# A change to a kernel

A Trainium2 kernel in raw Bass. Each change is traced through the code before it is run; then its result is given, and at the end why.

## The inputs

From the reference program:

~~~python
D_MODEL = 1024
BATCH = 1
SEQ = 256
DEPTH = 2
DEC_BATCH = 8
DEC_SEQ = 4
PAST_LEN = 1024
PAGE_SIZE = 128
HEAD_DIM = 64
MIX_W = D_MODEL
CONV_CH = MIX_W // 4
CONV_WIDTH = 31
ATTN_GROUPS = ((128, 1), (512, 4), (2048, 16))
HEADS_PER_GROUP = (MIX_W - CONV_CH) // 2 // HEAD_DIM // len(ATTN_GROUPS)
ATTN_HEADS = HEADS_PER_GROUP * len(ATTN_GROUPS)
ATTN_W = ATTN_HEADS * HEAD_DIM
ATTN_SCALE = HEAD_DIM ** -0.5
RWKV_HEADS = (MIX_W - CONV_CH - ATTN_W) // HEAD_DIM
RWKV_W = RWKV_HEADS * HEAD_DIM
LORA_DECAY = 64
LORA_AAA = 64
LORA_GATE = 128
LNX_EPS = 64e-5
ROPE_THETA = 10000.0
MEM_TOKENS = 256
XATTN_HEADS = 4
XATTN_HEAD_DIM = D_MODEL // XATTN_HEADS
D_FF = 2816
NORM_EPS = 1e-6
A_COLS = 2 * CONV_CH
B_COLS = 3 * ATTN_W
C_COLS = 3 * RWKV_W + LORA_DECAY + LORA_AAA + LORA_GATE
IN_COLS = A_COLS + B_COLS + C_COLS
F32 = jnp.float32
kernel_name = 'hymba_conv_dilated_rwkv7_macaron_step'
~~~

The reference program's inputs, by name, type and shape:

~~~text
x_prompt: float32 [1, 256, 1024]
x_sample: float32 [8, 4, 1024]
cache_conv: float32 [2, 8, 30, 256]
cache_win1_k: float32 [2, 8, 128, 2, 64]
cache_win1_v: float32 [2, 8, 128, 2, 64]
cache_win2_k: float32 [2, 8, 512, 2, 64]
cache_win2_v: float32 [2, 8, 512, 2, 64]
cache_win3_k: float32 [2, 8, 1024, 2, 64]
cache_win3_v: float32 [2, 8, 1024, 2, 64]
state_shift: float32 [2, 8, 1408]
state_wkv: float32 [2, 8, 6, 64, 64]
cache_mem_k: float32 [2, 8, 256, 4, 256]
cache_mem_v: float32 [2, 8, 256, 4, 256]
mem_prompt: float32 [1, 256, 1024]
ffn1_norm: float32 [2, 1024]
ffn1_w_gate: float32 [2, 1024, 2816]
ffn1_w_up: float32 [2, 1024, 2816]
ffn1_w_down: float32 [2, 2816, 1024]
mix_norm: float32 [2, 1024]
w_in: float32 [2, 1024, 3072]
w_out: float32 [2, 1024, 1024]
conv_w: float32 [2, 31, 256]
conv_b: float32 [2, 256]
conv_ln_g: float32 [2, 256]
conv_ln_b: float32 [2, 256]
rwkv_shift_mix: float32 [2, 1408]
rwkv_w0: float32 [2, 384]
rwkv_w_up: float32 [2, 64, 384]
rwkv_a0: float32 [2, 384]
rwkv_a_up: float32 [2, 64, 384]
rwkv_g_up: float32 [2, 128, 384]
rwkv_k_k: float32 [2, 384]
rwkv_k_a: float32 [2, 384]
rwkv_r_k: float32 [2, 6, 64]
rwkv_lnx_g: float32 [2, 384]
rwkv_lnx_b: float32 [2, 384]
xattn_norm: float32 [2, 1024]
mem_norm: float32 [2, 1024]
xattn_w_q: float32 [2, 1024, 1024]
xattn_w_kv: float32 [2, 1024, 2048]
xattn_w_o: float32 [2, 1024, 1024]
ffn2_norm: float32 [2, 1024]
ffn2_w_gate: float32 [2, 1024, 2816]
ffn2_w_up: float32 [2, 1024, 2816]
ffn2_w_down: float32 [2, 2816, 1024]
final_norm: float32 [1024]
~~~

## The kernel

This version passes the check below. Parts that the changes do not touch are left out, as marked.

~~~python
from contextlib import ExitStack
import numpy as np
import concourse.bass as bass
from concourse import mybir
F32 = mybir.dt.float32
F32R = mybir.dt.float32r
ALU = mybir.AluOpType
ACT = mybir.ActivationFunctionType
AX_X = mybir.AxisListType.X
P = 128
DEPTH, D_MODEL, D_FF = 2, 1024, 2816
TP, DEC_BATCH, DEC_SEQ = 256, 8, 4
TS = DEC_BATCH * DEC_SEQ
T = TP + TS
PAST_LEN = 1024
MEM = 256
KT = D_MODEL // P
FT = D_FF // P
HD = 64
# ... lines 20 to 22 left out
G = len(GROUPS)
CACHED = tuple(min(w, PAST_LEN) for w, _ in GROUPS)
ATTN_SCALE, X_SCALE = HD ** -0.5, 256 ** -0.5
NORM_EPS, CONV_EPS, LNX_EPS = 1e-6, 1e-5, 64e-5
HALF_DECAY = 0.5 * float(np.exp(-0.5))
# ... lines 28 to 52 stand in the diff
REST = NSLAB - ROUNDS * NSLOT
ARENA = 23910
NSTORE = 9
PAR, NPAR = {}, 0
for _name, _n in (("ffn1", 8), ("mix", 8), ("xattn", 8), ("mem", 8), ("ffn2", 8), ("final", 8), ("conv_w", 2 * TAPS),
# ... lines 58 to 62 left out
CON, NCON = {}, 0
for _name, _n in (("ident", P), ("ones", P), ("heads", P), ("turn", P), ("cos", T), ("sin", T), ("mask", 2 * G * TP),
                  ("mask_s", G * (P + TS)), ("level1", 2 * P), ("levels", len(LEVELS) * P), ("strict", P), ("upper", P),
                  ("s_masks", 6 * TS), ("s_batch", DEC_BATCH), ("scan", J * T)):
    CON[_name] = NCON
    NCON += _n
def constants():
# ... lines 70 to 77 left out
    turn = np.zeros((P, P))
# ... lines 79 to 81 left out
    half = HD // 2
# ... lines 83 to 95 left out
    key = np.arange(P)
# ... lines 97 to 120 left out
class Line:
    def __init__(self, sem, known):
        self.sem, self.n, self.at, self.last = sem, 0, {}, None
        self.known, self.total = known if known else ({}, 1)
    def done(self, ins, name=None):
        if ins is not self.last:
            self.n += 1
            ins.then_inc(self.sem, 1)
            self.last = ins
        if name is not None:
            assert self.at.setdefault(name, self.n) == self.n, name
        return ins
# ... lines 133 to 136 left out
    def value(self, l, name):
        return l * self.total + (self.total + (self.known.get(name, 1) if self.known else 1))
# ... lines 139 to 142 left out
def program(nc, x_in, mem_in, stream, small, consts, conv_hist, wkv_in, copies, outs, known=None):
    (y_out, conv_out, kv_out, shift_out, wkv_p_out, wkv_s_out, memk_out, memv_out) = outs
    known = known or {}
    with ExitStack() as ctx:
        def sb(name, shape):
            return ctx.enter_context(nc.sbuf_tensor(name, shape, F32))
        def sem(name):
            return ctx.enter_context(nc.semaphore(name))
        bank = [ctx.enter_context(nc.psum_tensor(f"bank{i}", [P, 512], F32)) for i in range(8)]
# ... lines 152 to 158 left out
        h_lo, h_hi = split_at("h_lo", [P, KT, T], h_at), split_at("h_hi", [P, KT, T], h_at + KT * T * 4)
        w_hi = ctx.enter_context(nc.sbuf_tensor("w_hi", [P, NW, UNIT], F32R))
        w_lo = ctx.enter_context(nc.sbuf_tensor("w_lo", [P, NW, UNIT], F32R))
        par_all = sb("par_all", [P, DEPTH, NPAR])
# ... lines 163 to 169 stand in the diff
        def c(name, n, rows=P, at=0):
            return con[0:rows, CON[name] + at:CON[name] + at + n]
        ident, ones, heads = c("ident", P), c("ones", P), c("heads", P)
# ... lines 173 to 194 left out
        ox_hi, hm_hi = over("ox_hi", top[0], KT, T), over("hm_hi", top[0], KT, MEM)
        top[0] += KT * T
        ox_lo, hm_lo = over("ox_lo", top[0], KT, T), over("hm_lo", top[0], KT, MEM)
        hm = take(KT * T)[:, 0:KT * MEM].rearrange("p (a b) -> p a b", a=KT)
        kx = take(KT, MEM)
        vx = take(2, 4 * MEM)
        pxT = take(4, 2, TP)
        memx = pxT.rearrange("p a b c -> p (a b) c")
        px = take(10, MEM)
        qz = take(KT, DEC_BATCH, 32)
        pxsT = take(2, 2, P)
        oxs = take(2, D_MODEL)
        xstat = take(4, 10)
        top[0] = 0
        xs = take(NC_TILES, T)
        qkv = take(3 * G, T)
# ... lines 211 to 215 left out
        wend = take(J, 2 + DEC_BATCH)
        wmid1 = take(J, 1)
        mids = take(J, 2)
# ... lines 219 to 222 left out
        ld, cl, w_c, w_p, w_i = (take(J, T) for _ in range(5))
# ... lines 224 to 247 left out
        qbd = take(G, 64)
        ss = take(G * (P + TS))
        ssT, ssn = take(G, 64), take(G, 64)
# ... lines 251 to 256 left out
        def bt(ap):
            return ap.rearrange("p (b t) -> p b t", t=DEC_SEQ)
        tensor_done, vector_done, scalar_done = sem("tensor_done"), sem("vector_done"), sem("scalar_done")
# ... lines 260 to 265 stand in the diff
        stored = sem("stored")
        copied = sem("copied")
        TL, VL, SL, PL = (Line(s, known.get(n)) for s, n in ((tensor_done, "t"), (vector_done, "v"), (scalar_done, "s"),
                                                             (pool_done, "p")))
        store_known = known.get("stores", {})
        stores = {}
        block = ctx.enter_context(nc.Block())
        @block.sync
# ... lines 274 to 280 stand in the diff
                    held = n - NSLOT if n >= NSLOT else n + NSLOT * (ROUNDS - (n >= REST))
# ... lines 282 to 289 stand in the diff
        def _(pool):
            n_stores = [0]
            def store(dst, src, name):
                pool.dma_start(dst, src).then_inc(stored, 16)
# ... lines 294 to 297 left out
            for l in range(DEPTH):
# ... lines 299 to 305 left out
                def products(tap):
                    for ch in range(2):
                        w = par[:, PAR["conv_w"] + ch * TAPS + tap:PAR["conv_w"] + ch * TAPS + tap + 1]
                        bias = par[:, PAR["conv_b"] + ch:PAR["conv_b"] + ch + 1]
# ... lines 310 to 344 left out
                pool.wait_ge(scalar_done, SL.value(l, ("kx", KT - 1)))
                store(memk_out[l], kx, "memk")
                pool.wait_ge(scalar_done, SL.value(l, ("vx", 7)))
# ... lines 348 to 352 left out
        def landed(l, n):
            s = n % NSLOT
            per = ROUNDS + (s < REST)
            return slab_landed[s], l * (16 * per) + 16 * (n // NSLOT + 1)
        def raw_unit(u):
            n, half = SLAB_OF_UNIT[u]
            return slots[:, n % NSLOT, half * UNIT:(half + 1) * UNIT]
        def next_unit(u):
            return u + NW if all(not u < end <= u + NW for end in RUN_ENDS) else None
        def sample_out(a, half, hd):
            o = TP + half * TS // 2
            return a[:, 2 * hd:2 * hd + 2, o:o + TS // 2].rearrange("p a (b t) -> p a b t", t=DEC_SEQ)
        def head_columns(half, hd):
            a = bank[2 * half + hd // 2][:, (hd % 2) * 2 * P:(hd % 2 + 1) * 2 * P]
            return a.rearrange("p (a b c) -> p a b c", a=2, b=4)[:, :, :, 4 * hd:4 * hd + 4]
        def reached(l, line, name):
            return line.sem, line.value(l, name)
# ... lines 370 to 372 left out
        def _(pe):
# ... lines 374 to 376 left out
            for l in range(DEPTH):
                TL.begin_layer()
                free = [None] * 8
                def claim(b, released_by):
                    if free[b] is not None:
                        pe.wait_ge(*reached(l, *free[b]))
                    free[b] = released_by
                def arrived(n):
                    pe.wait_ge(*landed(l, n))
                    return slots[:, n % NSLOT, :]
                def split(u, k):
                    pe.wait_ge(vector_done, VL.value(l, ("lo", u)))
                    return tuple(w[:, u % NW, :].rearrange("p (k c) -> p k c", k=k) for w in (w_hi, w_lo))
                def mm3(out, lhs, rhs, start, stop):
                    mm(out, lhs[0], rhs[0], start=start, stop=False)
                    mm(out, lhs[0], rhs[1], start=False, stop=False)
                    return mm(out, lhs[1], rhs[0], start=False, stop=stop)
                def sum_squares(tag, n=T):
                    for k in range(KT):
# ... lines 396 to 398 left out
                        i = mm(bank[7][:, 0:n], ones, sq[:, k, 0:n], start=k == 0, stop=k == KT - 1)
# ... lines 400 to 406 stand in the diff
                        claim(ub, (VL, (tag, "hid", t)))
                        for b, o in ((gb, 0), (ub, 1)):
                            u = UNITS[tag] + 2 * t + o
                            hi, lo_ = split(u, KT)
                            for k in range(KT):
                                if t == 0 and o == 0:
                                    pe.wait_ge(vector_done, VL.value(l, (tag, "h_lo", k)))
# ... lines 414 to 417 left out
                    for q in range(2 * FT):
                        half, t = divmod(q, FT)
                        u = UNITS[tag] + 2 * FT + q // 2
                        if q % 2 == 0:
                            hi, lo_ = split(u, 2)
# ... lines 423 to 435 left out
                def columns(tag, first, tiles, src, src_name, banks, reader):
                    for t in tiles:
                        b = banks[t % len(banks)]
                        claim(b, reader(t))
                        hi, lo_ = split(first + t, KT)
                        for k in range(KT):
                            if t == 0:
                                pe.wait_ge(*reached(l, *src_name(k)))
                            i = mm3(bank[b][:, 0:src[0].shape[2]], (hi[:, k, :], lo_[:, k, :]), (src[0][:, k, :], src[1][:, k, :]),
                                    k == 0, k == KT - 1)
# ... lines 446 to 451 stand in the diff
                        return VL, ("glu", (t - 11) // 2)
                    return SL, ("in", t)
                def project(tiles):
                    columns("in", UNITS["in"], tiles, (h_hi, h_lo), lambda k: (VL, ("mix", "h_lo", k)), range(7), in_reader)
# ... lines 456 to 482 left out
                pe.wait_ge(vector_done, VL.value(l, "primed"))
# ... lines 484 to 686 left out
                def apply_probs(u):
# ... lines 688 to 697 left out
                    for g in range(G):
                        for kt in range(qt + 1):
                            pe.wait_ge(scalar_done, SL.value(l, ("pT", u, kt)))
# ... lines 701 to 704 left out
                for ct in range(3):
                    n, rows = (P, slice(ct * P, (ct + 1) * P)) if ct < 2 else (TS, slice(TP, T))
                    claim(4 + ct, (SL, ("vtok", ct)))
# ... lines 708 to 743 stand in the diff
                    i = nc.tensor.transpose(bank[2][0:64, o + P:o + P + TS], ssn[0:TS, g, :], ident[0:TS, 0:TS])
# ... lines 745 to 759 left out
                for g in range(G):
                    mm(bank[5][:, g * 64:(g + 1) * 64], vtok_s[0:TS, g, :], psn[0:TS, g, :], start=g == 0, stop=False,
                       skip_group_check=True)
                p5 = psT.rearrange("p g (b h t) -> p g b h t", b=DEC_BATCH, h=2)
# ... lines 764 to 770 stand in the diff
                    for t in range(DEC_SEQ):
                        mm(o5[:, 1, b_, :, t], vc[:, P * (1 + t):P * (2 + t)], p5[:, 1, b_, :, t], **kw)
                    for t in range(2):
# ... lines 774 to 802 stand in the diff
                        claim(hd, (SL, ("xexp", u + 1)))
                    for dt in range(2):
# ... lines 805 to 841 stand in the diff
                            claim(b, (SL, ("oxs", half, n)))
                        for kt in range(2):
# ... lines 844 to 861 stand in the diff
            l = DEPTH - 1
            for k in range(KT):
                pe.wait_ge(scalar_done, SL.value(l, ("final", "sq", k)))
                i = mm(bank[7][:, 0:T], ones, sq[:, k, :], start=k == 0, stop=k == KT - 1)
            TL.done(i, ("final", "ss"))
        @block.scalar
        def _(act):
            act.sem_inc(scalar_done, SL.total)
            act.wait_ge(start_landed, 48)
            fn = nc.scalar.activation
            for l in range(DEPTH):
                SL.begin_layer()
                def copy(out, in_, name=None):
                    return SL.done(nc.scalar.copy(out, in_), name)
                def split(u):
                    if u is None:
                        return
                    act.wait_ge(*landed(l, SLAB_OF_UNIT[u][0]))
                    if u >= NW:
                        act.wait_ge(tensor_done, TL.value(l, ("unit", u - NW)))
                    else:
                        held = max(v for v in range(NUNIT) if v % NW == u % NW)
                        act.wait_ge(tensor_done, TL.value_before(l, ("unit", held)))
                    copy(w_hi[:, u % NW, :], raw_unit(u), ("hi", u))
                def rms(tag, src, rs_, n, ready, between=lambda: None, hi=None):
                    for k in range(KT):
# ... lines 888 to 893 stand in the diff
                        for k in range(KT):
                            act.wait_ge(vector_done, VL.value(l, (tag, "h", k)))
                            copy(hi[:, k, 0:n], (h if hi is h_hi else hm)[:, k, 0:n], (tag, "h_hi", k))
                def ffn(tag, ready, between=lambda: None):
                    first = UNITS[tag]
# ... lines 899 to 912 left out
                rms("mix", x, rs, T, lambda k: act.wait_ge(vector_done, VL.value(l, ("ffn1", "x", k // 4))), hi=h_hi)
# ... lines 914 to 950 left out
                act.wait_ge(vector_done, VL.value(l, "centred"))
# ... lines 952 to 961 left out
                act.wait_ge(vector_done, VL.value(l, "primed"))
# ... lines 963 to 1010 left out
                def probs(u):
# ... lines 1012 to 1014 left out
                    SL.done(fn(sp_[:, qt, 0:n], sp_[:, qt, 0:n], ACT.Exp, scale=ATTN_SCALE, bias=astat[:, 1, u:u + 1],
                               accum_out=astat[:, 2, u:u + 1]), ("exp", u))
                for u in range(5):
                    if u < 4:
                        probs(u)
                    if u:
                        v = u - 1
                        hh, qt = divmod(v, 2)
                        for kt in range(qt + 1):
                            act.wait_ge(tensor_done, TL.value(l, ("pT", v, kt)))
                            copy(spT[:, v % 2, :, kt, :], bank[4 + kt][:, 0:G * P].rearrange("p (g c) -> p g c", g=G), ("pT", v, kt))
                        act.wait_ge(tensor_done, TL.value(l, ("attn", v)))
                        r_ = slice(hh * HD, (hh + 1) * HD)
# ... lines 1028 to 1036 stand in the diff
                act.wait_ge(tensor_done, TL.value(l, "psT"))
                copy(psT, bank[3][:, 0:G * 64].rearrange("p (g c) -> p g c", g=G), "psT")
# ... lines 1039 to 1055 left out
                for t in range(KT):
# ... lines 1057 to 1060 left out
                    copy(qz[:, t, :, 4 * (t // 2):4 * (t // 2) + 4], bt(bank[t % 7][:, TP:T]), ("qx", t))
                    split(next_unit(UNITS["q"] + t))
                act.wait_ge(mem_landed, 16 * l + 16)
# ... lines 1064 to 1099 stand in the diff
                            copy(sample_out(ox_hi, half, hd), head_columns(half, hd), ("oxs_hi", half, hd))
                def ready2(k):
                    split(next_unit(UNITS["o"] + k))
                    act.wait_ge(vector_done, VL.value(l, ("x_o", k)))
                    if k == 0:
                        act.wait_ge(stored, store_value(l, "memv"))
# ... lines 1106 to 1109 left out
        def _(dve):
            dve.sem_inc(vector_done, VL.total)
            dve.wait_ge(start_landed, 48)
            tt, ts, stt = nc.vector.tensor_tensor, nc.vector.tensor_scalar, nc.vector.scalar_tensor_tensor
            cp = nc.vector.tensor_copy
            for l in range(DEPTH):
                VL.begin_layer()
                def settle():
                    dve.wait_ge(vector_done, VL.so_far(l))
# ... lines 1119 to 1124 left out
                def split(u):
                    if u is not None:
                        dve.wait_ge(scalar_done, SL.value(l, ("hi", u)))
                        low(w_lo[:, u % NW, :], raw_unit(u), w_hi[:, u % NW, :], ("lo", u))
# ... lines 1129 to 1138 left out
                def ffn(tag):
                    first = UNITS[tag]
# ... lines 1141 to 1158 left out
                            D(stt(x[:, k, :], bank[4 + d if half == 0 else d][:, 0:T], 0.25, x[:, k, :], ALU.mult, ALU.add),
                              (tag, "x", half) if d == 3 else None)
# ... lines 1161 to 1166 stand in the diff
                D(cp(f_s[:, :, :, 0], par[:, PAR["state_shift"]:PAR["state_shift"] + NC_TILES * 8]
                     .rearrange("p (c b) -> p c b", b=DEC_BATCH)))
                D(nc.vector.memset(up[:, :, 0:HIST], 0.0))
                settle()
# ... lines 1171 to 1204 left out
                D(nc.vector.tensor_tensor_scan(fl(cl), c("scan", J * T), fl(ld), 0.0, ALU.mult, ALU.add))
                settle()
                for ct in range(2):
                    D(cp(mids[:, :, ct:ct + 1], cl[:, :, ct * P + 63:ct * P + 64]))
# ... lines 1209 to 1217 stand in the diff
                for j in range(J):
                    dve.wait_ge(scalar_done, SL.value(l, ("lora", 1, j)))
                D(ts(aa, aa, 0.5, 0.5, ALU.mult, ALU.add))
                settle()
# ... lines 1222 to 1241 left out
                D(tt(r_p, xs[:, C_R:C_R + J, :], w_c, ALU.mult))
                settle()
                D(tt(b_p, b_p, w_i, ALU.mult))
# ... lines 1245 to 1253 stand in the diff
                    return a.rearrange("p (j s) -> p j s", j=J)
                for ct in range(2):
                    for kind in range(5):
                        for hh in range(2):
                            src = j3(bank[(kind * 2 + hh) % 8][:, 0:J * P])
                            dve.wait_ge(tensor_done, TL.value(l, ("pair", ct, kind, hh)))
# ... lines 1260 to 1273 left out
                    for m in range(len(LEVELS)):
# ... lines 1275 to 1283 left out
                        if ct == 0:
                            dve.wait_ge(tensor_done, TL.value(l, ("turn", m)))
# ... lines 1286 to 1387 left out
                def unit(u):
# ... lines 1389 to 1420 left out
                D(nc.vector.memset(qz, 0.0), "qz_clear")
                normalise("xattn", x, h, rs, T, (h_hi, h_lo))
                for t in range(KT):
# ... lines 1424 to 1441 stand in the diff
                        ox_hi[:, 2 * d:2 * d + 2, 0:TP], ("ox_lo", d))
                for u in range(NW):
                    split(UNITS["o"] + u)
# ... lines 1445 to 1467 left out
    both = pack_columns(np.stack([gate, up], 2).reshape(D_MODEL, 2 * D_FF))
# ... lines 1469 to 1477 left out
def pack_layer(i, l):
    k, v = ([i[f"cache_win{g}_{n}"][l] for g in (1, 2, 3)] for n in "kv")
    B = DEC_BATCH
    def phases(a, dil):
        return a.reshape(B, a.shape[1] // dil, dil, 2, HD).transpose(0, 2, 1, 3, 4)[:, :4]
    kc = np.concatenate([a.reshape(B, -1, P) for a in (k[0], phases(k[1], 4), phases(k[2], 16))], 1)
    vc = np.concatenate([a.reshape(B, -1, P) for a in (v[0], phases(v[1], 4), phases(v[2], 16))], 1)
    kc = kc.transpose(0, 2, 1).reshape(B // 2, 2, P, 896).transpose(0, 2, 1, 3).reshape(B // 2, P, 1792)
    vc = vc.reshape(B // 2, 2, 7, P, P).transpose(0, 3, 1, 2, 4).reshape(B // 2, P, 1792)
    memk = i["cache_mem_k"][l].reshape(B, MEM, KT, P).transpose(0, 3, 2, 1).reshape(B, P, SLAB)
    memv = i["cache_mem_v"][l].reshape(B, 2, P, D_MODEL).transpose(0, 2, 1, 3).reshape(B, P, SLAB)
    parts = {"ffn1": pack_ffn(i, l, "ffn1"), "in": pack_columns(i["w_in"][l][:, in_order()]), "wink": pad(kc), "winv": pad(vc),
# ... lines 1490 to 1496 stand in the diff
        return v.reshape(-1, P).T
    lora = np.concatenate([np.concatenate([i["rwkv_w_up"][l], i["rwkv_a_up"][l]], 0), i["rwkv_g_up"][l]], 1)
    parts = [cols(i["ffn1_norm"][l]), cols(i["mix_norm"][l]), cols(i["xattn_norm"][l]), cols(i["mem_norm"][l]),
# ... lines 1500 to 1506 left out
    both = np.concatenate([xp.reshape(TP, D_MODEL), xs_.reshape(TS, D_MODEL)], 0)
# ... lines 1508 to 1532 left out
    copies = []
# ... lines 1534 to 1540 left out
def unpack(r):
    B, L = DEC_BATCH, DEPTH
    y = r["out_y"].transpose(2, 1, 0).reshape(T, D_MODEL)
    conv = r["out_conv"].transpose(0, 3, 2, 1).reshape(L, HIST + B * HIST, 256)
    kv = r["out_kv"].reshape(L, 2, HD, 2, G, T).transpose(3, 4, 0, 5, 1, 2)
# ... lines 1546 to 1562 left out
    memk = r["out_memk"].transpose(0, 3, 2, 1).reshape(L, 1, MEM, 4, 256)
    memv = r["out_memv"].transpose(0, 2, 1, 3).reshape(L, 1, MEM, 4, 256)
# ... lines 1565 to 1568 left out
    return tuple(np.ascontiguousarray(a) for a in out)
# ... lines 1570 to 1578 left out
~~~

## The check

Each version is built for the chip and then run in the instruction-level simulator with its race detector on. The run must end, and the outputs must be finite and agree with the reference within bounds. A version can fail by a data race, a semaphore race, a deadlock, NaN or inf, wrong values, a read of memory that it has not written, or a refusal by the build. The simulator fills memory that was never written with NaN and refuses most reads of bytes that still belong to an earlier tile.

## Change 1, to the kernel above

~~~diff
--- before.py
+++ after.py
@@ -28,25 +28,32 @@
 NEG = -1e30
 J = 3
 LEVELS = (2, 4, 8, 16, 32, 64)
+K_BANKS = (0, 1, 2, 3, 6, 7)
+V_BANKS = (6, 7, 6, 7, 0, 1, 2, 3)
 IN_CUT = (18, 20)
 C_LO, C_G, C_K, C_R, C_V = 0, 1, 2, 5, 8
 NC_TILES = 11
 IN_TILES = 24
 SLAB = 2048
 NSLOT = 4
+MEMK_EARLY = 6
 STAGES = (("ffn1", 33), ("in", 12), ("wink", 4), ("winv", 4), ("out", 4), ("q", 4), ("kv", 8),
           ("memk", 8), ("memv", 8), ("o", 4), ("ffn2", 33))
 UNIT = SLAB // 2
 NW = 3
 CACHES = ("wink", "winv", "memk", "memv")
-BASE, UNITS, NSLAB, NUNIT, UNIT_OF_SLAB = {}, {}, 0, 0, {}
-for _name, _n in STAGES:
-    BASE[_name], UNITS[_name] = NSLAB, NUNIT
+ORDER = [(_name, _i) for _name, _n in STAGES for _i in range(_n)]
+for _i in range(MEMK_EARLY):
+    ORDER.remove(("memk", _i))
+    ORDER.insert(ORDER.index(("kv", _i + 1)) + 1, ("memk", _i))
+SLAB_AT = {key: n for n, key in enumerate(ORDER)}
+NSLAB = len(ORDER)
+UNITS, NUNIT, UNIT_OF_SLAB = {}, 0, {}
+for _n, (_name, _i) in enumerate(ORDER):
     if _name not in CACHES:
-        for _s in range(_n):
-            UNIT_OF_SLAB[NSLAB + _s] = NUNIT + 2 * _s
-        NUNIT += 2 * _n
-    NSLAB += _n
+        UNITS.setdefault(_name, NUNIT)
+        UNIT_OF_SLAB[_n] = NUNIT
+        NUNIT += 2
 SLAB_OF_UNIT = {u + half: (n, half) for n, u in UNIT_OF_SLAB.items() for half in range(2)}
 RUN_ENDS = (UNITS["out"], UNITS["o"], NUNIT)
 ROUNDS = NSLAB // NSLOT
@@ -163,7 +170,7 @@
         con = sb("con", [P, NCON])
         rs = sb("rs", [P, T])
         halves = sb("halves", [P, 2 * J])[:]
-        tmp2 = sb("tmp2", [P, 8])
+        warm = sb("warm", [P, 1])[:]
         mem_rs = sb("mem_rs", [P, MEM])
         arena = sb("arena", [P, ARENA])
         arena_at = nc.sbuf_base - ARENA * 4
@@ -260,6 +267,7 @@
         pool_done = sem("pool_done")
         slab_landed = [sem(f"slab_landed{i}") for i in range(NSLOT)]
         start_landed = sem("start_landed")
+        con_landed = sem("con_landed")
         layer_landed = sem("layer_landed")
         wkv_landed = sem("wkv_landed")
         mem_landed = sem("mem_landed")
@@ -274,7 +282,8 @@
         def _(sp):
             sp.dma_start(x[:], x_in).then_inc(start_landed, 16)
             sp.dma_start(par_all[:], small).then_inc(start_landed, 16)
-            sp.dma_start(con[:], consts).then_inc(start_landed, 16)
+            first = CON["turn"]
+            sp.dma_start(con[:, 0:first], consts[:, 0:first]).then_inc(start_landed, 16)
             flat = stream.rearrange("l n p c -> (l n) p c")
             for l in range(DEPTH):
                 for n in range(NSLAB):
@@ -282,8 +291,10 @@
                     line, name = (VL, ("lo", UNIT_OF_SLAB[held] + 1)) if held in UNIT_OF_SLAB else (TL, ("slab", held))
                     sp.wait_ge(line.sem, line.value(l, name) if n >= NSLOT else line.value_before(l, name))
                     sp.dma_start(slots[:, n % NSLOT, :], stream[l, n]).then_inc(slab_landed[n % NSLOT], 16)
-                    if n in (40, 46, 52, 58, 64, 70):
-                        src, dst = copies[(n - 40) // 6]
+                    if l == 0 and n == NSLOT + 4:
+                        sp.dma_start(con[:, first:], consts[:, first:]).then_inc(con_landed, 16)
+                    if n % 5 == 4 and n // 5 < len(copies):
+                        src, dst = copies[n // 5]
                         sp.dma_start(dst[l], src[l]).then_inc(copied, 16)
             sp.wait_ge(copied, 16 * 6 * DEPTH)
         @block.gpsimd
@@ -400,7 +411,6 @@
                     TL.done(i, (tag, "ss"))
                 def ffn(tag):
                     sum_squares(tag)
-                    at = BASE[tag]
                     for t in range(FT):
                         gb, ub = (t % 2) * 2, (t % 2) * 2 + 1
                         claim(gb, (VL, (tag, "gated", t)))
@@ -446,6 +456,7 @@
                         TL.done(i, ("unit", first + t))
                         TL.done(i, (tag, "cols", t))
                 ffn("ffn1")
+                pe.wait_ge(con_landed, 16)
                 sum_squares("mix")
                 def in_reader(t):
                     if t in (11, 13):
@@ -708,36 +719,35 @@
                     for g in range(G):
                         i = nc.tensor.transpose(bank[4 + ct][0:n, g * P:(g + 1) * P], qkv[:, 2 * G + g, rows], ident)
                     TL.done(i, ("vtok", ct))
+                q5 = qbd[:, :, :].rearrange("p g (b h t) -> p g b h t", b=DEC_BATCH, h=2)
+                def cache_scores(pair):
+                    if pair == 0:
+                        claim(1, (SL, "sT"))
+                        pe.wait_ge(vector_done, VL.value(l, "qbd"))
+                    w = arrived(SLAB_AT["wink", pair])
+                    for b_ in (2 * pair, 2 * pair + 1):
+                        kc = w[:, (b_ % 2) * 896:(b_ % 2 + 1) * 896]
+                        o5 = bank[1][:, 0:G * 64].rearrange("p (g b h t) -> p g b h t", g=G, b=DEC_BATCH, h=2)
+                        mm(o5[:, 0, b_], kc[:, 0:P], q5[:, 0, b_], start=True, stop=True)
+                        for t in range(DEC_SEQ):
+                            mm(o5[:, 1, b_, :, t], kc[:, P * (1 + t):P * (2 + t)], q5[:, 1, b_, :, t], start=True, stop=True)
+                        for t in range(2):
+                            i = mm(o5[:, 2, b_, :, 2 * t:2 * t + 2], kc[:, P * (5 + t):P * (6 + t)], q5[:, 2, b_, :, 2 * t:2 * t + 2],
+                                   start=True, stop=True)
+                    TL.done(i, ("slab", SLAB_AT["wink", pair]))
+                    if pair == 3:
+                        for g in range(G):
+                            i = mm(bank[1][0:TS, (G + g) * 64:(G + g + 1) * 64], qkv[:, G + g, TP:T], qbd[:, g, :], start=True, stop=True)
+                        TL.done(i, "sT")
                 pe.wait_ge(vector_done, VL.value(l, "roped"))
                 for u in range(5):
                     if u < 4:
                         scores(u)
+                        cache_scores(u)
                     if u:
                         apply_probs(u - 1)
-                claim(0, (SL, "sT"))
-                claim(1, (SL, "sn"))
-                pe.wait_ge(vector_done, VL.value(l, "qbd"))
-                q5 = qbd[:, :, :].rearrange("p g (b h t) -> p g b h t", b=DEC_BATCH, h=2)
-                for b_ in range(DEC_BATCH):
-                    if b_ % 2 == 0:
-                        w = arrived(BASE["wink"] + b_ // 2)
-                    kc = w[:, (b_ % 2) * 896:(b_ % 2 + 1) * 896]
-                    o5 = bank[0][:, 0:G * 64].rearrange("p (g b h t) -> p g b h t", g=G, b=DEC_BATCH, h=2)
-                    mm(o5[:, 0, b_], kc[:, 0:P], q5[:, 0, b_], start=True, stop=True)
-                    for t in range(DEC_SEQ):
-                        mm(o5[:, 1, b_, :, t], kc[:, P * (1 + t):P * (2 + t)], q5[:, 1, b_, :, t], start=True, stop=True)
-                    for t in range(2):
-                        i = mm(o5[:, 2, b_, :, 2 * t:2 * t + 2], kc[:, P * (5 + t):P * (6 + t)], q5[:, 2, b_, :, 2 * t:2 * t + 2],
-                               start=True, stop=True)
-                    if b_ % 2:
-                        TL.done(i, ("slab", BASE["wink"] + b_ // 2))
-                TL.done(i, "sT")
-                for g in range(G):
-                    i = mm(bank[1][0:TS, g * 64:(g + 1) * 64], qkv[:, G + g, TP:T], qbd[:, g, :], start=True, stop=True)
-                TL.done(i, "sn")
                 claim(2, (VL, "s_scores"))
                 pe.wait_ge(scalar_done, SL.value(l, "sT"))
-                pe.wait_ge(scalar_done, SL.value(l, "sn"))
                 for g in range(G):
                     o = g * (P + TS)
                     nc.tensor.transpose(bank[2][0:64, o:o + P], ssT[:, g, :], ident)
@@ -764,7 +774,7 @@
                 o5 = bank[5][:, 0:G * 64].rearrange("p (g b h t) -> p g b h t", g=G, b=DEC_BATCH, h=2)
                 for b_ in range(DEC_BATCH):
                     if b_ % 2 == 0:
-                        w = arrived(BASE["winv"] + b_ // 2)
+                        w = arrived(SLAB_AT["winv", b_ // 2])
                     vc = w[:, (b_ % 2) * 896:(b_ % 2 + 1) * 896]
                     kw = dict(start=False, stop=True, skip_group_check=True)
                     mm(o5[:, 0, b_], vc[:, 0:P], p5[:, 0, b_], **kw)
@@ -774,29 +784,29 @@
                         i = mm(o5[:, 2, b_, :, 2 * t:2 * t + 2], vc[:, P * (5 + t):P * (6 + t)], p5[:, 2, b_, :, 2 * t:2 * t + 2],
                                **kw)
                     if b_ % 2:
-                        TL.done(i, ("slab", BASE["winv"] + b_ // 2))
+                        TL.done(i, ("slab", SLAB_AT["winv", b_ // 2]))
                 TL.done(i, "s_attn")
                 columns("out", UNITS["out"], range(KT), (h_hi, h_lo), lambda k: (VL, "attn_lo"), range(7), lambda t: (VL, ("x_out", t)))
                 sum_squares("xattn")
                 columns("q", UNITS["q"], range(KT), (h_hi, h_lo), lambda k: (VL, ("xattn", "h_lo", k)), range(7), lambda t: (SL, ("qx", t)))
                 sum_squares("mem", MEM)
-                columns("k", UNITS["kv"], range(KT), (hm_hi, hm_lo), lambda k: (VL, ("mem", "h_lo", k)), range(7), lambda t: (SL, ("kx", t)))
+                def sample_scores(b_):
+                    half, q4 = divmod(b_, 4)
+                    if q4 == 0:
+                        claim(4 + half, (SL, ("xexp", 8 + half)))
+                    w = arrived(SLAB_AT["memk", b_]).rearrange("p (d m) -> p d m", d=KT)
+                    for dt in range(KT):
+                        i = mm(bank[4 + half][q4 * 32:(q4 + 1) * 32, 0:MEM], qz[:, dt, b_, :], w[:, dt, :], start=dt == 0,
+                               stop=dt == KT - 1, skip_group_check=True)
+                    TL.done(i, ("slab", SLAB_AT["memk", b_]))
+                    if q4 == 3:
+                        TL.done(i, ("xs", 8 + half))
                 for n in range(4):
-                    for mt in range(2):
-                        claim((n * 2 + mt) % 7, (SL, ("vx", n * 2 + mt)))
-                    for half in range(2):
-                        u = UNITS["kv"] + KT + 2 * n + half
-                        hi, lo_ = split(u, KT // 2)
-                        for mt in range(2):
-                            for k4 in range(KT // 2):
-                                k, s_ = half * (KT // 2) + k4, slice(mt * P, (mt + 1) * P)
-                                i = mm3(bank[(n * 2 + mt) % 7][:, 0:256], (hm_hi[:, k, s_], hm_lo[:, k, s_]),
-                                        (hi[:, k4, :], lo_[:, k4, :]), k == 0, k == KT - 1)
-                            if mt:
-                                TL.done(i, ("unit", u))
-                            if half:
-                                TL.done(i, ("vx", n * 2 + mt))
-                pe.wait_ge(scalar_done, SL.value(l, ("vx", 7)))
+                    columns("k", UNITS["kv"], (2 * n, 2 * n + 1), (hm_hi, hm_lo), lambda k: (VL, ("mem", "h_lo", k)), K_BANKS,
+                            lambda t: (SL, ("kx", t)))
+                    if n:
+                        sample_scores(n - 1)
+                pe.wait_ge(scalar_done, SL.value(l, ("kx", KT - 1)))
                 for u in range(8):
                     hd, qt = divmod(u, 2)
                     if qt == 0:
@@ -805,37 +815,63 @@
                         i = mm(bank[hd][:, qt * MEM:(qt + 1) * MEM], qx[:, 2 * hd + dt, qt * P:(qt + 1) * P], kx[:, 2 * hd + dt, :],
                                start=dt == 0, stop=dt == 1)
                     TL.done(i, ("xs", u))
-                for b_ in range(DEC_BATCH):
-                    half, q4 = divmod(b_, 4)
-                    if q4 == 0:
-                        claim(4 + half, (SL, ("xexp", 8 + half)))
-                    w = arrived(BASE["memk"] + b_).rearrange("p (d m) -> p d m", d=KT)
-                    for dt in range(KT):
-                        i = mm(bank[4 + half][q4 * 32:(q4 + 1) * 32, 0:MEM], qz[:, dt, b_, :], w[:, dt, :], start=dt == 0,
-                               stop=dt == KT - 1, skip_group_check=True)
-                    TL.done(i, ("slab", BASE["memk"] + b_))
-                    if q4 == 3:
-                        TL.done(i, ("xs", 8 + half))
-                for u in range(10):
+                for n in range(4):
+                    for mt in range(2):
+                        claim(V_BANKS[n * 2 + mt], (SL, ("vx", n * 2 + mt)))
+                    for half in range(2):
+                        u = UNITS["kv"] + KT + 2 * n + half
+                        hi, lo_ = split(u, KT // 2)
+                        for mt in range(2):
+                            for k4 in range(KT // 2):
+                                k, s_ = half * (KT // 2) + k4, slice(mt * P, (mt + 1) * P)
+                                i = mm3(bank[V_BANKS[n * 2 + mt]][:, 0:256], (hm_hi[:, k, s_], hm_lo[:, k, s_]),
+                                        (hi[:, k4, :], lo_[:, k4, :]), k == 0, k == KT - 1)
+                            if mt:
+                                TL.done(i, ("unit", u))
+                            if half:
+                                TL.done(i, ("vx", n * 2 + mt))
+                    if n + 3 < MEMK_EARLY:
+                        sample_scores(n + 3)
+                for b_ in range(MEMK_EARLY, DEC_BATCH):
+                    sample_scores(b_)
+                def probs_T(u):
                     b = (6, 7)[u % 2]
                     claim(b, (SL, ("xpT", u)))
                     pe.wait_ge(vector_done, VL.value(l, ("xprobs", u)))
                     for kt in range(2):
                         i = nc.tensor.transpose(bank[b][:, kt * P:(kt + 1) * P], px[:, u, kt * P:(kt + 1) * P], ident)
                     TL.done(i, ("xpT", u))
+                def prompt_out(hd):
+                    claim(hd, (VL, ("ox_lo", hd)))
+                    pe.wait_ge(scalar_done, SL.value(l, ("xpT", 2 * hd + 1)))
+                    if hd == 0:
+                        pe.wait_ge(scalar_done, SL.value(l, ("vx", 7)))
+                    for dt in (2 * hd, 2 * hd + 1):
+                        for kt in range(2):
+                            i = mm(bank[hd][:, (dt % 2) * TP:(dt % 2 + 1) * TP], vx[:, kt, dt * P:(dt + 1) * P], pxT[:, hd, kt, :],
+                                   start=kt == 0, stop=kt == 1)
+                    TL.done(i, ("ox", hd))
+                for hd in range(4):
+                    probs_T(2 * hd)
+                    probs_T(2 * hd + 1)
+                    if hd:
+                        prompt_out(hd - 1)
+                probs_T(8)
+                prompt_out(3)
+                probs_T(9)
                 pe.wait_ge(scalar_done, SL.value(l, ("xpT", 9)))
-                for dt in range(8):
-                    b = (0, 1, 2, 3)[dt // 2]
-                    if dt % 2 == 0:
-                        claim(b, (VL, ("ox_lo", dt // 2)))
-                    for kt in range(2):
-                        i = mm(bank[b][:, (dt % 2) * TP:(dt % 2 + 1) * TP], vx[:, kt, dt * P:(dt + 1) * P], pxT[:, dt // 2, kt, :],
-                               start=kt == 0, stop=kt == 1)
-                    if dt % 2:
-                        TL.done(i, ("ox", dt // 2))
+                def channels_back(half):
+                    for n in range(2):
+                        b = 2 * half + n
+                        claim(b, (VL, ("oxs_lo", half, n)))
+                        pe.wait_ge(scalar_done, SL.value(l, ("oxs", half, n)))
+                        for d in range(4):
+                            dt = 4 * n + d
+                            i = nc.tensor.transpose(bank[b][:, d * P:(d + 1) * P], oxs[:, half, dt * P:(dt + 1) * P], ident)
+                        TL.done(i, ("oxsT", half, n))
                 for b_ in range(DEC_BATCH):
                     half, q4 = divmod(b_, 4)
-                    w = arrived(BASE["memv"] + b_).rearrange("p (k c) -> p k c", k=2)
+                    w = arrived(SLAB_AT["memv", b_]).rearrange("p (k c) -> p k c", k=2)
                     for n in range(2):
                         b = 4 + 2 * half + n
                         if q4 == 0:
@@ -844,18 +880,12 @@
                             i = mm(bank[b][q4 * 32:(q4 + 1) * 32, :], pxsT[:, kt, half, q4 * 32:(q4 + 1) * 32],
                                    w[:, kt, n * 512:(n + 1) * 512], start=kt == 0, stop=kt == 1, skip_group_check=True)
                         if n == 1:
-                            TL.done(i, ("slab", BASE["memv"] + b_))
+                            TL.done(i, ("slab", SLAB_AT["memv", b_]))
                         if q4 == 3:
                             TL.done(i, ("oxs", half, n))
-                for half in range(2):
-                    for n in range(2):
-                        b = 2 * half + n
-                        claim(b, (VL, ("oxs_lo", half, n)))
-                        pe.wait_ge(scalar_done, SL.value(l, ("oxs", half, n)))
-                        for d in range(4):
-                            dt = 4 * n + d
-                            i = nc.tensor.transpose(bank[b][:, d * P:(d + 1) * P], oxs[:, half, dt * P:(dt + 1) * P], ident)
-                        TL.done(i, ("oxsT", half, n))
+                    if b_ == 5:
+                        channels_back(0)
+                channels_back(1)
                 columns("o", UNITS["o"], range(KT), (ox_hi, ox_lo), lambda k: (VL, ("oxs_lo", 1, 1)),
                         (5, 6, 7, 0, 1, 2, 3), lambda t: (VL, ("x_o", t)))
                 ffn("ffn2")
@@ -888,6 +918,7 @@
                         ready(k)
                         SL.done(fn(sq[:, k, 0:n], src[:, k, 0:n], ACT.Square), (tag, "sq", k))
                     between()
+                    SL.done(fn(warm, con[:, CON["ones"]:CON["ones"] + 1], ACT.Sqrt))
                     act.wait_ge(tensor_done, TL.value(l, (tag, "ss")))
                     SL.done(fn(rs_[:, 0:n], bank[7][:, 0:n], ACT.Sqrt, bias=NORM_EPS, scale=1.0 / D_MODEL), (tag, "rms"))
                     if hi is not None:
@@ -1028,9 +1059,8 @@
                         copy(h[r_, 2:2 + G, qt * P:(qt + 1) * P], bank[6 + hh][r_, 0:G * P].rearrange("p (g c) -> p g c", g=G),
                              ("attn", v))
                 act.wait_ge(tensor_done, TL.value(l, "sT"))
-                copy(ssT, bank[0][:, 0:G * 64].rearrange("p (g c) -> p g c", g=G), "sT")
-                act.wait_ge(tensor_done, TL.value(l, "sn"))
-                copy(ssn[0:TS], bank[1][0:TS, 0:G * 64].rearrange("p (g c) -> p g c", g=G), "sn")
+                copy(ssT, bank[1][:, 0:G * 64].rearrange("p (g c) -> p g c", g=G))
+                copy(ssn[0:TS], bank[1][0:TS, G * 64:2 * G * 64].rearrange("p (g c) -> p g c", g=G), "sT")
                 act.wait_ge(vector_done, VL.value(l, ("nmax", 4)))
                 SL.done(fn(ss[0:64], ss[0:64], ACT.Exp, scale=ATTN_SCALE, bias=astat[0:64, 1, 4:5],
                            accum_out=astat[0:64, 2, 4:5]), ("exp", 4))
@@ -1064,36 +1094,45 @@
                 rms("mem", memx, mem_rs, MEM, lambda k: None, hi=hm_hi)
                 for t in range(KT):
                     act.wait_ge(tensor_done, TL.value(l, ("k", "cols", t)))
-                    copy(kx[:, t, :], bank[t % 7][:, 0:MEM], ("kx", t))
+                    copy(kx[:, t, :], bank[K_BANKS[t % 6]][:, 0:MEM], ("kx", t))
                     split(next_unit(UNITS["kv"] + t))
-                for n in range(4):
-                    split(next_unit(UNITS["kv"] + KT + 2 * n))
-                    for mt in range(2):
-                        m = 2 * n + mt
-                        act.wait_ge(tensor_done, TL.value(l, ("vx", m)))
-                        copy(vx[:, mt, n * 256:(n + 1) * 256], bank[m % 7][:, 0:256], ("vx", m))
-                    split(next_unit(UNITS["kv"] + KT + 2 * n + 1))
                 def xexp(u):
                     src = bank[u // 2][:, (u % 2) * MEM:(u % 2 + 1) * MEM] if u < 8 else bank[u - 4][:, 0:MEM]
                     act.wait_ge(vector_done, VL.value(l, ("xnmax", u)))
                     SL.done(fn(px[:, u, :], src, ACT.Exp, scale=X_SCALE, bias=xstat[:, 1, u:u + 1],
                                accum_out=xstat[:, 2, u:u + 1]), ("xexp", u))
-                for u in range(10):
-                    xexp(u)
-                for u in range(10):
+                for n in range(4):
+                    xexp(2 * n)
+                    split(next_unit(UNITS["kv"] + KT + 2 * n))
+                    xexp(2 * n + 1)
+                    for mt in range(2):
+                        m = 2 * n + mt
+                        act.wait_ge(tensor_done, TL.value(l, ("vx", m)))
+                        copy(vx[:, mt, n * 256:(n + 1) * 256], bank[V_BANKS[m]][:, 0:256], ("vx", m))
+                    split(next_unit(UNITS["kv"] + KT + 2 * n + 1))
+                xexp(8)
+                xexp(9)
+                def probs_T(u):
                     act.wait_ge(tensor_done, TL.value(l, ("xpT", u)))
                     out = pxT[:, u // 2, :, (u % 2) * P:(u % 2 + 1) * P] if u < 8 else pxsT[:, :, u - 8, :]
                     copy(out, bank[6 + u % 2][:, 0:2 * P].rearrange("p (k c) -> p k c", k=2), ("xpT", u))
-                for d in range(4):
-                    act.wait_ge(tensor_done, TL.value(l, ("ox", d)))
-                    copy(ox_hi[:, 2 * d:2 * d + 2, 0:TP], bank[d][:, :].rearrange("p (a c) -> p a c", a=2), ("ox", d))
+                def prompt_out(hd):
+                    act.wait_ge(tensor_done, TL.value(l, ("ox", hd)))
+                    copy(ox_hi[:, 2 * hd:2 * hd + 2, 0:TP], bank[hd][:, :].rearrange("p (a c) -> p a c", a=2), ("ox", hd))
+                for hd in range(4):
+                    probs_T(2 * hd)
+                    probs_T(2 * hd + 1)
+                    if hd:
+                        prompt_out(hd - 1)
+                probs_T(8)
+                probs_T(9)
+                prompt_out(3)
                 for u in range(NW):
                     split(UNITS["o"] + u)
                 for half in range(2):
                     for n in range(2):
                         act.wait_ge(tensor_done, TL.value(l, ("oxs", half, n)))
                         copy(oxs[:, half, n * 512:(n + 1) * 512], bank[4 + 2 * half + n][:, :], ("oxs", half, n))
-                for half in range(2):
                     for n in range(2):
                         act.wait_ge(tensor_done, TL.value(l, ("oxsT", half, n)))
                         for hd in (2 * n, 2 * n + 1):
@@ -1161,6 +1200,7 @@
                 for u in range(NW):
                     split(u)
                 ffn("ffn1")
+                dve.wait_ge(con_landed, 16)
                 D(ts(halves, par[:, PAR["w0"]:PAR["w0"] + 2 * J], 0.5, None, ALU.mult), "halves")
                 normalise("mix", x, h, rs, T, (h_hi, h_lo))
                 D(nc.vector.memset(f_p[:, :, 0:1], 0.0))
@@ -1209,9 +1249,9 @@
                 settle()
                 for ct in range(2):
                     for j in range(J):
-                        D(ts(cl[:, j, ct * P:(ct + 1) * P], cl[:, j, ct * P:(ct + 1) * P], mids[:, j, ct:ct + 1], None, ALU.subtract))
-                settle()
-                D(cp(tmp2[:, 0:1], mids[:, 0, 0:1]), "centred")
+                        D(ts(cl[:, j, ct * P:(ct + 1) * P], cl[:, j, ct * P:(ct + 1) * P], mids[:, j, ct:ct + 1], None, ALU.subtract),
+                          "centred" if (ct, j) == (1, J - 1) else None)
+                settle()
                 D(tt(ld, cl, ld, ALU.subtract), "before")
                 split(next_unit(UNITS["in"] + IN_CUT[0]))
                 split(next_unit(UNITS["in"] + IN_CUT[0] + 1))
@@ -1245,9 +1285,7 @@
                 dve.wait_ge(scalar_done, SL.value(l, "w_mid"))
                 D(tt(wend[:, :, 0:1], w_c[:, :, P - 1:P], wmid1, ALU.mult))
                 D(cp(wend[:, :, 1:2], w_c[:, :, TP - 1:TP]))
-                D(cp(wend[:, :, 2:], w_c[:, :, TP + DEC_SEQ - 1:T:DEC_SEQ]))
-                settle()
-                D(cp(tmp2[:, 0:1], mids[:, 0, 0:1]), "primed")
+                D(cp(wend[:, :, 2:], w_c[:, :, TP + DEC_SEQ - 1:T:DEC_SEQ]), "primed")
                 def b3(mask, n=J):
                     return mask.unsqueeze(1).to_broadcast([mask.shape[0], n, mask.shape[1]])
                 def j3(a):
@@ -1424,18 +1462,31 @@
                     split(next_unit(UNITS["q"] + t))
                 dve.wait_ge(mem_landed, 16 * l + 16)
                 normalise("mem", memx, hm, mem_rs, MEM, (hm_hi, hm_lo))
-                for t in range(2 * KT):
+                for t in range(KT):
                     split(next_unit(UNITS["kv"] + t))
-                for u in range(10):
+                def row_max(u):
                     src = bank[u // 2][:, (u % 2) * MEM:(u % 2 + 1) * MEM] if u < 8 else bank[u - 4][:, 0:MEM]
                     dve.wait_ge(tensor_done, TL.value(l, ("xs", u | 1 if u < 8 else u)))
                     D(nc.vector.tensor_reduce(xstat[:, 0, u:u + 1], src, AX_X, ALU.max))
                     settle()
                     D(ts(xstat[:, 1, u:u + 1], xstat[:, 0, u:u + 1], -X_SCALE, None, ALU.mult), ("xnmax", u))
+                def weigh(u):
                     dve.wait_ge(scalar_done, SL.value(l, ("xexp", u)))
                     D(nc.vector.reciprocal(xstat[:, 3, u:u + 1], xstat[:, 2, u:u + 1]))
                     settle()
                     D(ts(px[:, u, :], px[:, u, :], xstat[:, 3, u:u + 1], None, ALU.mult), ("xprobs", u))
+                row_max(0)
+                row_max(1)
+                for u in range(8):
+                    if u % 2 and u < 7:
+                        row_max(u + 1)
+                        row_max(u + 2)
+                    split(next_unit(UNITS["kv"] + KT + u))
+                    weigh(u)
+                row_max(8)
+                weigh(8)
+                row_max(9)
+                weigh(9)
                 for d in range(4):
                     dve.wait_ge(scalar_done, SL.value(l, ("ox", d)))
                     low(ox_lo[:, 2 * d:2 * d + 2, 0:TP], bank[d][:, :].rearrange("p (a c) -> p a c", a=2),
@@ -1490,7 +1541,7 @@
              "out": pack_columns(i["w_out"][l]), "q": pack_columns(i["xattn_w_q"][l]), "kv": np.concatenate([
                  pack_columns(i["xattn_w_kv"][l][:, :D_MODEL]), pack_columns(i["xattn_w_kv"][l][:, D_MODEL:], 256)], 0),
              "memk": memk, "memv": memv, "o": pack_columns(i["xattn_w_o"][l]), "ffn2": pack_ffn(i, l, "ffn2")}
-    return np.concatenate([parts[name] for name, _ in STAGES], 0)
+    return np.stack([parts[name][n] for name, n in ORDER])
 def pack_small(i, l):
     c0 = in_order()[:NC_TILES * P] - 1664
     def cols(v):
~~~

### Trace

1. The hunks in order.
   - Constants: `K_BANKS`, `V_BANKS`, `ORDER`, `SLAB_AT`; `BASE` removed.
   - `tmp2` becomes `warm`. `con_landed` is new, and the `con` load is split at `CON["turn"]`.
   - Copies issue at new slab numbers.
   - PE: `con_landed` wait; `cache_scores` interleaved and moved to bank 1; `winv` via `SLAB_AT`.
   - PE cross attention: K in banks 0,1,2,3,6,7, `sample_scores` in 4/5, V after the prompt scores, then `probs_T`, `prompt_out`, `channels_back`.
   - ACT: a `warm` Sqrt; `sT`/`sn` merged; cross-attention order changed.
   - DVE: `con_landed` wait; `centred` and `primed` put on real instructions; `row_max`/`weigh` split. Packing by `ORDER`.

2. Stream order. Each `memk i` with i below `MEMK_EARLY` goes after `kv i+1`. Counted from kv0, the positions are a0 kv0, a1 kv1, a2 mk0, a3 kv2, a4 mk1, a5 kv3, a6 mk2, a7 kv4, a8 mk3, a9 kv5, a10 mk4, a11 kv6, a12 mk5, a13 kv7, a14 mk6, a15 mk7, a16–a23 memv, a24 o0, a25 o1. Units are numbered over weight slabs only, so kv units stay 16 in a row. `pack_layer` stacks by the same `ORDER`. NSLAB stays 122.

3. Start loads. `start_landed` still gets 3×16 = 48. The rest of `con` issues at l=0, n=8. ident, ones and heads lie before `turn`. PE and DVE wait `con_landed` after ffn1, and the `warm` operand is in `ones`. Any other `con` reads by Pool or ACT would be in left-out lines. Copies issue at n = 4,9,14,19,24,29: six per layer, matching `16 * 6 * DEPTH`.

4. `cache_scores`. The four pairs run after `scores(0..3)`, and pair 3 adds columns 192:384 of bank 1, within 512. Every matmul is its own start/stop group on its own columns, so cleared written-bits harm no open sum. ACT copies both ranges, naming `sT` on the second; the count wait covers the first. Could `claim(1, (SL, "sT"))` trap a later `scores`, or could `qbd` come too late? The banks of `scores` and the line that makes `qbd` are left out; nothing printed shows a cycle.

5. `centred` now sits on the sixth subtract. Its value counts all earlier DVE increments, and `settle()` still precedes `tt(ld, cl, ...)`. `primed` sits on the last `wend` copy without a settle. PE waits `primed`, and the next printed DVE reads follow a wait for `("pair", ...)` from PE, so the earlier writes are complete by then.

6. K columns. t=0..7 take banks 0,1,2,3,6,7,0,1; ACT reads `K_BANKS[t % 6]`, the same. t=0 claims bank 0, held by q's t=7, hence waits `qx 7`; all `qz` writes are then complete before `sample_scores(0)`. Bank 7 at t=5: `mem` `h_lo` was waited at t=0, which follows `rms` reading bank 7.

7. Slots during K. ACT t=5 splits unit 8 (kv4, a7), needing a6 issued, so a2 released: `sample_scores(0)` runs after tiles 2,3. ACT t=7 splits unit 10 (kv5, a9), needing a8, so a4 released: `sample_scores(1)` runs after tiles 4,5. PE's tile 7 needs only unit 7 (a5). No cycle.

8. V, first trip. PE finishes all prompt scores, then claims banks 6,7 (`kx 4`, `kx 5`) and uses units 8,9, already split. ACT: `xexp(0)`, unit 11 after TL unit 8, `xexp(1)`, `vx 0,1`, unit 12. DVE has done `row_max(0)` and `row_max(1)` before waiting for `hi` 11. Unit 12 is kv6 (a11), needing a7 (`lo` 9) and a10, hence a6 (mk2), all released.

9. Middle and last trips. DVE at u=1 does `row_max(2)` and `(3)` before split 12, so `xexp(2)` can precede unit 13. Unit 14 (a13) needs a9 (`lo` 11) and a12, hence a8 (mk3, done after V n=0). At u=3 `row_max(4)` and `(5)` free `xexp(4)`, then unit 15 waits TL unit 12. PE for n=2 claims banks 0,1 by `xexp 1`, `xexp 3`, both before it on ACT. For n=3 it claims 2,3 by `xexp 5`, `xexp 7`; ACT does `xexp(7)` before `vx 6`. DVE's u=5..7 splits are `None` at the run end. mk6 and mk7 follow, then `row_max(8)`, `weigh(8)`, `row_max(9)`. It closes.

10. Do `row_max(1)` and `xexp(0)` touch one bank? `xexp(0)` needs only `xnmax 0`, then reads bank 0 columns 0:256, while DVE may be reading bank 0 columns 256:512. Formerly DVE waited `xexp 0` first. The Trainium skill's PSUM page says that reads by ScalarE and VectorE at once on a bank × quadrant collide on silicon. The columns differ and neither writes, so this is no data dependence; it fails only if the race detector counts read against read. It stays open.

11. Probabilities. PE's `probs_T(0)` and `(1)` claim banks 6,7 held by `vx 2,3`. PE order 0,1,2,3, out 0, … 8, out 3, 9 meets ACT order … 8, 9, out 3: PE's out 3 needs `xpT 7` and `vx 7`, both earlier on ACT. `ox_hi` overlays `hm_hi`, but ACT writes it after `("ox", 0)`, which follows every V matmul. `vx` is guarded by `vx 7`, `pxT` by `xpT 2*hd+1`, and `memx` in `pxT` was read before `xprobs`.

12. Tail. Before copying `oxs`, ACT splits o units 0..2, which need a24 and a25, hence memv4 and memv5 released. PE releases memv5 at `b_ == 5` and only then enters `channels_back(0)`, which waits `oxs`. This closes exactly. Banks 0,1 are claimed by `ox_lo 0,1`, 2,3 by `ox_lo 2,3`; ACT's half-by-half order matches PE's. Later DVE `oxs_lo` lines are left out.

13. `warm` is a [128,1] SBUF output with no reader; Sqrt of 1 is finite. It adds scalar counts, which `Line` numbers in order.

14. Weighing: every printed wait and slot chain closes, the tightest being memv5 before `channels_back(0)`. The riskiest new access is the paired `row_max` beside `xexp` in one bank: disjoint reads, with `claim` on `xexp 2*hd+1` holding PE's overwrite back. The unseen banks of `scores` are a smaller risk. A pass is expected, with the shared-bank reads as the main doubt.

Verdict before the run: it passes the check (chance of passing: 66 in 100).

### Result

The version failed with a data race.

~~~text
PsumBankConflict: PSUM bank conflict (core 0): Activation READ(bank0) and the earlier DVE READ(bank0) both use PSUM bank 0, partitions 0-31, and nothing orders them: the earlier instruction is DVE instruction #554 and engine Activation is only synchronized with DVE instructions through #553.
Prior Instruction I-18029 : DVE TensorReduce wait:S[tensor_done]>=720 out=[dt.float32@arena_set+22529:[[23910, 128], [1, 1]]] in=[dt.float32@bank0_set+256:[[512, 128], [1, 256]]] op=AluOpType.max axis=AxisListType.X  update:S[vector_done]++1
Current Instruction I-15163 : ACT Activation wait:S[vector_done]>=1334 out=[dt.float32@arena_set+15360:[[23910, 128], [1, 256]], dt.float32@arena_set+22548:[[23910, 128], [1, 1]]] in=[dt.float32@bank0_set:[[512, 128], [1, 256]], dt.float32@arena_set+22538:[[23910, 128], [1, 1]], 0.0625, 0] func=ActivationFunctionType.Exp  update:S[scalar_done]++1
~~~

## Trying a fix

Step 10 found it: the Prior Instruction, DVE #554, is `row_max(1)` on `bank0_set+256`; the Current Instruction is `xexp(0)`, whose `vector_done>=1334` (`xnmax 0`) covers only #553. Pairs 2/3, 4/5 and 6/7 repeat it. Each even `xexp` must wait for its odd partner's `xnmax`.

~~~diff
--- before.py
+++ after.py
@@ -1099,5 +1099,5 @@
                 def xexp(u):
                     src = bank[u // 2][:, (u % 2) * MEM:(u % 2 + 1) * MEM] if u < 8 else bank[u - 4][:, 0:MEM]
-                    act.wait_ge(vector_done, VL.value(l, ("xnmax", u)))
+                    act.wait_ge(vector_done, VL.value(l, ("xnmax", u | 1 if u < 8 else u)))
                     SL.done(fn(px[:, u, :], src, ACT.Exp, scale=X_SCALE, bias=xstat[:, 1, u:u + 1],
                                accum_out=xstat[:, 2, u:u + 1]), ("xexp", u))
~~~

Both `row_max` calls on a bank now finish before ACT reads it. DVE issues each pair together, before the split or `weigh` that waits for ACT, so the longer wait closes no cycle. Units 8 and 9 use separate banks and keep their waits. No count or space changes. The remaining risk is a second fault in the reordered tail or in layer 1, partly resting on left-out `oxs_lo` lines. Chance of passing: 82 in 100.

The patched version passed the check.

The pass confirms that ordering both `row_max` calls before the even `xexp` cures the conflict and that nothing behind it fails; it was not run on a chip. The overlap inside a bank is given up. "Each even `xexp` must wait" is stronger than the message supports: a DVE wait for `xexp(0)` before `row_max(1)` would also order that pair. The four-pair cure was tested only as one patch.

## Why change 1 failed

The rule comes from the message and from the Trainium skill's PSUM page: two engines on one bank and quadrant must be ordered, reads included, whatever the columns. Before the change, DVE's `SL.value(l, ("xexp", u))` wait stood in the same loop body, ahead of the next unit's reduce.

A chip would be harmed too where the reads overlap in time: the page measured `PSUM_COLLISION` and wrong data for such reads. This kernel on a chip: not run.

The trace in hindsight. Step 10 found the exact pair and left it open: "it fails only if the race detector counts read against read". It had just cited the PSUM page, which says that such reads collide on silicon, and that page also states that disjoint columns do not help. "The columns differ and neither writes, so this is no data dependence" is true but does not answer a bank rule, and the check runs with its race detector on.

Step 14 repeats the error by calling the access "disjoint reads" and offering the `claim` on `xexp 2*hd+1`. That claim holds PE's overwrite back; it orders nothing between DVE's odd reduce and ACT's even exponential. The slot and unit counts of steps 7 to 9 and 12 hold, and the patched version kept them.

To carry over. When a change lets one engine run ahead in a PSUM bank that another engine also uses, check that each access by one engine is ordered against the other engine's accesses to that bank and quadrant, reads of disjoint columns included.
